# A change to a kernel

A Trainium2 kernel in Tile. Each change is traced through the code before it is run; then its result is given, and at the end why.

## The inputs

From the reference program:

~~~python
D_MODEL = 2048
BATCH = 1
SEQ = 256
DEPTH = 2
N_META = 16
N_A_LAYERS = DEPTH // 2
N_B_LAYERS = DEPTH - N_A_LAYERS
D_RNN = 5 * D_MODEL // 4
N_GATE_BLOCKS = 16
GATE_BLOCK = D_RNN // N_GATE_BLOCKS
CONV_WIDTH = 4
LRU_C = 8.0
HEAD_DIM = 128
N_DIFF_HEADS = D_MODEL // (2 * HEAD_DIM)
QK_WIDTH = 2 * N_DIFF_HEADS * HEAD_DIM
V_WIDTH = N_DIFF_HEADS * 2 * HEAD_DIM
D_FF = 4 * D_MODEL
ROPE_THETA = 10000.0
Q_BLOCK = 128
NORM_EPS = 1e-6
SUBLN_EPS = 1e-5
kernel_name = "yoco_rglru_diffattn_hybrid"
_drawn_inputs = setup_inputs
def setup_inputs(seed: int = 0) -> dict:
    key = jax.random.key(seed)
    ks = jax.random.split(key, 24)
    f32 = jnp.float32
    def nrm(k, shape, fan_in):
        return jax.random.normal(k, shape, f32) * (fan_in ** -0.5)
    def gain(k, shape):
        return 1.0 + 0.05 * jax.random.normal(k, shape, f32)
    u = jax.random.uniform(ks[10], (N_A_LAYERS, D_RNN), f32, minval=0.9, maxval=0.999)
    a0 = u ** (1.0 / LRU_C)
    a_lambda = jnp.log(a0) - jnp.log1p(-a0)
    return {
        "x": jax.random.normal(ks[0], (BATCH, SEQ, D_MODEL), f32),
        "meta_tokens": jax.random.normal(ks[1], (N_META, D_MODEL), f32),
        "a_norm_g": gain(ks[2], (N_A_LAYERS, D_MODEL)),
        "a_w_in": nrm(ks[3], (N_A_LAYERS, D_MODEL, 2 * D_RNN), D_MODEL),
        "a_conv_w": nrm(ks[4], (N_A_LAYERS, CONV_WIDTH, D_RNN), CONV_WIDTH),
        "a_conv_b": 0.02 * jax.random.normal(ks[5], (N_A_LAYERS, D_RNN), f32),
        "a_w_r": nrm(ks[6], (N_A_LAYERS, N_GATE_BLOCKS, GATE_BLOCK, GATE_BLOCK), GATE_BLOCK),
        "a_b_r": 0.02 * jax.random.normal(ks[7], (N_A_LAYERS, D_RNN), f32),
        "a_w_i": nrm(ks[8], (N_A_LAYERS, N_GATE_BLOCKS, GATE_BLOCK, GATE_BLOCK), GATE_BLOCK),
        "a_b_i": 0.02 * jax.random.normal(ks[9], (N_A_LAYERS, D_RNN), f32),
        "a_lambda": a_lambda,
        "a_w_out": nrm(ks[11], (N_A_LAYERS, D_RNN, D_MODEL), D_RNN),
        "kv_norm_g": gain(ks[12], (D_MODEL,)),
        "w_kv": nrm(ks[13], (D_MODEL, QK_WIDTH + V_WIDTH), D_MODEL),
        "b_norm_g": gain(ks[14], (N_B_LAYERS, D_MODEL)),
        "b_w_q": nrm(ks[15], (N_B_LAYERS, D_MODEL, QK_WIDTH), D_MODEL),
        "b_lambda": 0.1 * jax.random.normal(ks[16], (N_B_LAYERS, 4, HEAD_DIM), f32),
        "b_subln_g": gain(ks[17], (N_B_LAYERS, 2 * HEAD_DIM)),
        "b_w_o": nrm(ks[18], (N_B_LAYERS, V_WIDTH, D_MODEL), V_WIDTH),
        "mlp_norm_g": gain(ks[19], (DEPTH, D_MODEL)),
        "mlp_w1": nrm(ks[20], (DEPTH, D_MODEL, D_FF), D_MODEL),
        "mlp_w2": nrm(ks[21], (DEPTH, D_FF, D_MODEL), D_FF),
        "final_norm_g": gain(ks[22], (D_MODEL,)),
    }
def setup_inputs(seed=0):
    import zlib
    import numpy as np
    out = dict(_drawn_inputs(seed))
    spreads = {}
    factors = {'a_b_r': 8.0, 'a_b_i': 8.0, 'kv_norm_g': 2.716, 'b_norm_g': 6.325, 'b_subln_g': 3.041}
    for name, (base, spread) in spreads.items():
        noise = np.random.default_rng([zlib.crc32(name.encode()), seed]).standard_normal(out[name].shape)
        drawn = base * np.exp(spread * noise) if base else spread * noise
        out[name] = __import__('jax').numpy.asarray(drawn.astype(out[name].dtype))
    for name, factor in factors.items():
        out[name] = (out[name] * factor).astype(out[name].dtype)
    return out
~~~

## The kernel

This version passes the check below.

~~~python
import math
from contextlib import ExitStack
import numpy as np
import concourse.bass as bass
import concourse.tile as tile
from concourse import mybir
from concourse._compat import with_exitstack
from concourse.masks import make_identity
F32 = mybir.dt.float32
F32R = mybir.dt.float32r
AF = mybir.ActivationFunctionType
ALU = mybir.AluOpType
AX = mybir.AxisListType
PSUM = bass.MemoryType.PSUM
P = 128
D = 2048
SEQ = 256
NM = 16
T = NM + SEQ
KT = D // P
DR = 2560
RT = DR // P
FF = 8192
NH = 8
HD = 128
NG = 4
GW = NG * P
EPS = 1e-6
SUB_EPS = 1e-5
LAMBDA_INIT = 0.8 - 0.6 * math.exp(-0.3 * 1)
NEG = -1.0e30
FCH = 8
NF = FF // (FCH * P)
GELU_C = math.sqrt(2.0 / math.pi)
WBUFS = 3
AHEAD = 2
WARM = 10
GO = [0, 0, 1, 2, 3]
GN = [2, 3, 3, 3, 2]
GC = [0, 256, 640, 1024, 1408]
GWIDTH = 1664
@with_exitstack
def trunk(ctx: ExitStack, tc: tile.TileContext, a: dict, out: bass.AP):
    nc = tc.nc
    const = ctx.enter_context(tc.tile_pool(name="const", bufs=1))
    wp = ctx.enter_context(tc.tile_pool(name="wp", bufs=WBUFS))
    up = ctx.enter_context(tc.tile_pool(name="up", bufs=2 * KT))
    gps = ctx.enter_context(tc.tile_pool(name="gps", bufs=5, space=PSUM))
    mps = ctx.enter_context(tc.tile_pool(name="mps", bufs=3, space=PSUM))
    ctx.enter_context(tc.manual_schedule())
    def f32(ap):
        return ap.bitcast(F32)
    def act_tile(name):
        return up.tile([P, 2, T], F32R, tag="u", name=name)
    def acc_tile():
        return gps.tile([P, 512], F32, tag="acc", name="acc")
    def misc_tile():
        return mps.tile([P, 512], F32, tag="misc", name="misc")
    ones = const.tile([P, P], F32, name="ones")
    nc.gpsimd.memset(ones, 1.0)
    ident = const.tile([P, P], F32, name="ident")
    make_identity(nc, ident)
    eps = const.tile([P, 1], F32, name="eps")
    nc.gpsimd.memset(eps, EPS)
    sub_eps = const.tile([P, 1], F32, name="sub_eps")
    nc.gpsimd.memset(sub_eps, SUB_EPS)
    hT = const.tile([P, KT, T], F32, name="hT")
    rs = const.tile([P, T], F32, name="rs")
    ssum = const.tile([P, T], F32, name="ssum")
    cosr = const.tile([P, T], F32, name="cosr")
    sinr = const.tile([P, T], F32, name="sinr")
    sp = const.tile([P, 2, RT], F32, name="sp")
    par = [const.tile([P, P], F32, name=f"par{i}") for i in range(4)]
    stage = []
    where = {}
    rows = [0, 0, 0, 0]
    def param(s, name, src, n, queue=None):
        (queue or nc.gpsimd).dma_start(stage[s][rows[s] : rows[s] + n, :], src.rearrange("(r p) -> r p", p=P))
        where[name] = (s, rows[s])
        rows[s] += n
    def col(name, i=0):
        s, r = where[name]
        return par[s][:, r + i : r + i + 1]
    def cols(name, n, i=0):
        s, r = where[name]
        return par[s][:, r + i : r + i + n]
    def place_params(s):
        pt = misc_tile()
        nc.tensor.transpose(pt[:, : rows[s]], stage[s][: rows[s], :], ident[: rows[s], : rows[s]])
        nc.vector.tensor_copy(out=par[s][:, : rows[s]], in_=pt[:, : rows[s]])
    w_in, w_out, w_kv, w_q, w_o = a["a_w_in"][0], a["a_w_out"][0], a["w_kv"], a["b_w_q"][0], a["b_w_o"][0]
    w1s, w2s = [[a[name][i] for i in range(2)] for name in ("mlp_w1", "mlp_w2")]
    plan = []
    def plan_gemm(w, nk, k_base, n0):
        plan.extend((w, k_base + k0, n0) for k0 in range(0, nk, 4))
    def plan_mlp(layer):
        def first(f):
            for i in range(FCH // NG):
                plan_gemm(w1s[layer], KT, 0, f * FCH * P + i * GW)
        first(0)
        for f in range(NF):
            if f + 1 < NF:
                first(f + 1)
            for i in range(NG):
                plan_gemm(w2s[layer], FCH, f * FCH, i * GW)
    RNN_ORDER = (("x", 0), ("x", 1), ("g", 0), ("x", 2), ("g", 1), ("x", 3), ("g", 2), ("x", 4), ("g", 3), ("g", 4))
    for what, i in RNN_ORDER:
        plan_gemm(w_in, KT, 0, (DR if what == "x" else 0) + i * GW)
    for i in range(NG):
        plan_gemm(w_out, RT, 0, i * GW)
    plan_mlp(0)
    for i in range(NG):
        plan_gemm(w_q, KT, 0, i * GW)
    for i in range(NG):
        plan_gemm(w_kv, KT, 0, i * GW)
        plan_gemm(w_kv, KT, 0, D + i * GW)
    for i in range(NG):
        plan_gemm(w_o, KT, 0, i * GW)
    plan_mlp(1)
    loads, splits, used = [], [], [0]
    def load_next(parts=1):
        if len(loads) == len(plan):
            return
        w, k0, n0 = plan[len(loads)]
        wt = wp.tile([P, 4, GW], F32, tag="w", name="wt")
        for q in range(parts):
            lo, hi = q * 4 // parts, (q + 1) * 4 // parts
            nc.sync.dma_start(
                wt[:, lo:hi, :],
                w[(k0 + lo) * P : (k0 + hi) * P, n0 : n0 + GW].rearrange("(kt p) n -> p kt n", p=P),
            )
        loads.append(wt)
    def split_next():
        h = len(splits)
        if h == 2 * len(plan):
            return
        src = loads[h // 2][:, 2 * (h % 2) : 2 * (h % 2) + 2, :]
        wh = wp.tile([P, 2, GW], F32R, tag="wh", name="wh")
        wl = wp.tile([P, 2, GW], F32R, tag="wl", name="wl")
        nc.scalar.copy(out=wh, in_=src)
        nc.vector.tensor_tensor(out=wl, in0=src, in1=f32(wh), op=ALU.subtract)
        splits.append((wh, wl))
        if h % 2:
            load_next()
    def gemm(w, xs, n, k_base, n0, evac, side=()):
        accs = [acc_tile()[:, :n] for _ in range(NG)]
        nk = len(xs)
        for i in range(nk // 2):
            h = used[0]
            assert plan[h // 2][1:] == (k_base + 4 * (i // 2), n0) and plan[h // 2][0] is w
            while len(splits) < min(h + 1 + AHEAD, 2 * len(plan)):
                split_next()
            wh, wl = splits[h]
            used[0] += 1
            for j in range(NG):
                for kk in range(2):
                    k = 2 * i + kk
                    o = accs[j]
                    js = slice(j * P, (j + 1) * P)
                    x = xs[k]
                    nc.tensor.matmul(o, lhsT=wh[:, kk, js], rhs=x[:, 0, :n], start=k == 0, stop=False)
                    nc.tensor.matmul(o, lhsT=wh[:, kk, js], rhs=x[:, 1, :n], start=False, stop=False)
                    nc.tensor.matmul(o, lhsT=wl[:, kk, js], rhs=x[:, 0, :n], start=False, stop=k == nk - 1)
            if i < len(side):
                for f in side[i]:
                    f()
        evac(accs)
    def split_into(dsts, srcs, n):
        for dst, src in zip(dsts, srcs):
            nc.scalar.copy(out=dst[:, 0, :n], in_=src)
        for dst, src in zip(dsts, srcs):
            nc.vector.tensor_tensor(out=dst[:, 1, :n], in0=src, in1=f32(dst[:, 0, :n]), op=ALU.subtract)
    def scaled_inputs(ks, g, c0):
        n = T - c0
        us = [act_tile("u") for _ in ks]
        for u, k in zip(us, ks):
            nc.scalar.activation(out=u[:, 0, :n], in_=hT[:, k, c0:], func=AF.Copy, scale=col(g, k))
        for u, k in zip(us, ks):
            nc.vector.scalar_tensor_tensor(
                out=u[:, 1, :n], in0=hT[:, k, c0:], scalar=col(g, k), in1=f32(u[:, 0, :n]),
                op0=ALU.mult, op1=ALU.subtract,
            )
        return us
    def add_squares(pool, ks, c0):
        sqs = []
        for k in ks:
            sq = ssum if k == 0 else pool.tile([P, T], F32, tag="sq", name="sq", bufs=4)
            nc.scalar.activation(out=sq[:, c0:], in_=hT[:, k, c0:], func=AF.Square)
            sqs.append(sq)
        for k, sq in zip(ks, sqs):
            if k:
                nc.gpsimd.tensor_tensor(out=ssum[:, c0:], in0=ssum[:, c0:], in1=sq[:, c0:], op=ALU.add)
    def norm_scale(c0):
        pt = misc_tile()
        nc.tensor.matmul(pt[:, : T - c0], lhsT=ones, rhs=ssum[:, c0:], start=True, stop=True)
        nc.scalar.activation(out=rs[:, c0:], in_=pt[:, : T - c0], func=AF.Sqrt, scale=1.0 / D, bias=eps)
        nc.vector.reciprocal(out=rs[:, c0:], in_=rs[:, c0:])
    layer_a = ExitStack()
    gp = layer_a.enter_context(tc.tile_pool(name="gp", bufs=1))
    gstage = gp.tile([P, GWIDTH], F32, name="gstage")
    gh = gp.tile([P, GWIDTH], F32R, name="gh")
    gl = gp.tile([P, GWIDTH], F32R, name="gl")
    xps = [gp.tile([P, T + 3], F32, name=f"xp{i}") for i in range(4)]
    def load_gate(g, which):
        src = a[("a_w_r", "a_w_i")[which]][0]
        for b in range(4):
            lo = 160 * b
            while lo < 160 * (b + 1):
                i = lo // P
                hi = min(160 * (b + 1), (i + 1) * P)
                c = GC[i] + 160 * b - P * GO[i]
                nc.sync.dma_start(
                    gstage[lo - i * P : hi - i * P, c : c + 160], src[4 * g + b, lo - 160 * b : hi - 160 * b, :]
                )
                lo = hi
    with ExitStack() as ph:
        def row(name):
            return rp.tile([P, T], F32, tag="row", name=name, bufs=26)
        xr, xs, ge, gs, ys, gate, yt = {}, {}, {}, {}, {}, {}, []
        us = []
        inp = ExitStack()
        xin = inp.enter_context(tc.tile_pool(name="xin", bufs=4))
        tmp = inp.enter_context(tc.tile_pool(name="tmp0", bufs=1))
        stage += [tmp.tile([P, P], F32, name=f"stage{i}") for i in range(4)]
        sq = tmp.tile([P, 2, 4], F32, name="sq")
        nc.gpsimd.memset(gstage, 0.0)
        for xp in xps:
            nc.gpsimd.memset(xp[:, 0:3], 0.0)
        warm = misc_tile()
        for i in range(WARM):
            nc.tensor.matmul(warm[:, :P], lhsT=ones, rhs=ones, start=True, stop=True)
        param(3, "a_norm", a["a_norm_g"][0], KT, queue=nc.sync)
        xm = tmp.tile([NM, D], F32, name="xm")
        nc.sync.dma_start(xm, a["meta_tokens"])
        xts = []
        for c in range(KT // 4):
            cs = slice(c * GW, (c + 1) * GW)
            xt = xin.tile([P, 2, GW], F32, tag="xt", name="xt")
            nc.sync.dma_start(xt, a["x"][0][:, cs].rearrange("(t p) d -> p t d", p=P))
            xts.append(xt)
            if c == 0:
                load_next(parts=2)
        load_next()
        load_next()
        load_gate(0, 0)
        param(1, "conv_w", a["a_conv_w"][0].rearrange("j f -> (j f)"), 4 * RT)
        param(1, "conv_b", a["a_conv_b"][0], RT)
        param(1, "b_r", a["a_b_r"][0], RT)
        param(2, "b_i", a["a_b_i"][0], RT)
        param(2, "lam", a["a_lambda"][0], RT)
        param(0, "kv_norm", a["kv_norm_g"], KT)
        param(0, "b_norm", a["b_norm_g"][0], KT)
        param(0, "mlp0", a["mlp_norm_g"][0], KT)
        param(0, "mlp1", a["mlp_norm_g"][1], KT)
        param(0, "final", a["final_norm_g"], KT)
        param(0, "subln", a["b_subln_g"][0], 2)
        param(0, "b_lambda", a["b_lambda"][0].rearrange("i d -> (i d)"), 4)
        nc.gpsimd.dma_start(cosr, a["rope_cos"])
        nc.gpsimd.dma_start(sinr, a["rope_sin"])
        def turn_in(c):
            ks = range(4 * c, 4 * c + 4)
            pm = misc_tile()
            for j, k in enumerate(ks):
                nc.tensor.transpose(pm[:, j * P : j * P + NM], xm[:, k * P : (k + 1) * P], ident[:NM, :NM])
            nc.vector.tensor_copy(
                out=hT[:, 4 * c : 4 * c + 4, 0:NM], in_=pm.rearrange("p (j q) -> p j q", q=P)[:, :, :NM]
            )
            for t in range(2):
                pt = misc_tile()
                for j in range(4):
                    nc.tensor.transpose(pt[:, j * P : (j + 1) * P], xts[c][:, t, j * P : (j + 1) * P], ident)
                (nc.vector.tensor_copy, nc.scalar.copy)[t](
                    out=hT[:, 4 * c : 4 * c + 4, NM + t * P : NM + (t + 1) * P],
                    in_=pt.rearrange("p (j q) -> p j q", q=P),
                )
            us.extend(scaled_inputs(ks, "a_norm", 0))
        def token_squares(c):
            for t in range(2):
                junk = tmp.tile([P, GW], F32, tag="junk", name="junk", bufs=2)
                nc.scalar.activation(
                    out=junk, in_=xts[c][:, t, :], func=AF.Square, accum_out=sq[:, t, c : c + 1]
                )
        def first_scale():
            msq = tmp.tile([P, KT, NM], F32, name="msq")
            nc.scalar.activation(out=msq, in_=hT[:, :, 0:NM], func=AF.Square)
            ms = tmp.tile([P, NM], F32, name="ms")
            nc.vector.reduce_sum(out=ms, in_=msq.rearrange("p k t -> p t k"), axis=AX.X)
            one = tmp.tile([P, 2], F32, name="one")
            nc.vector.reduce_sum(out=one, in_=sq, axis=AX.X)
            pt = misc_tile()
            nc.tensor.matmul(pt[:, :NM], lhsT=ones, rhs=ms, start=True, stop=True)
            nc.scalar.activation(out=one, in_=one, func=AF.Sqrt, scale=1.0 / D, bias=eps)
            nc.scalar.activation(out=ms, in_=pt[:, :NM], func=AF.Sqrt, scale=1.0 / D, bias=eps)
            nc.vector.reciprocal(out=one, in_=one)
            nc.vector.reciprocal(out=rs[:, :NM], in_=ms)
            pt = misc_tile()
            for t in range(2):
                diag = tmp.tile([P, P], F32, name=f"diag{t}")
                nc.vector.tensor_scalar(
                    out=diag, in0=ident, scalar1=one[:, t : t + 1], scalar2=None, op0=ALU.mult
                )
                nc.tensor.matmul(pt[:, t * P : (t + 1) * P], lhsT=ones, rhs=diag, start=True, stop=True)
            nc.vector.tensor_copy(out=rs[:, NM:], in_=pt[:, :SEQ])
        def decay():
            lam = cols("lam", RT)
            lt = [rp.tile([P, RT], F32, name=f"lt{i}", bufs=1) for i in range(4)]
            nc.scalar.activation(out=lt[0], in_=lam, func=AF.Abs)
            nc.scalar.activation(out=lt[0], in_=lt[0], func=AF.Exp, scale=-1.0)
            nc.vector.tensor_scalar(out=lt[1], in0=lt[0], scalar1=2.0, scalar2=None, op0=ALU.add)
            nc.vector.reciprocal(out=lt[1], in_=lt[1])
            nc.vector.tensor_tensor(out=lt[1], in0=lt[0], in1=lt[1], op=ALU.mult)
            nc.vector.tensor_tensor(out=lt[2], in0=lt[1], in1=lt[1], op=ALU.mult)
            nc.vector.tensor_scalar(out=lt[3], in0=lt[2], scalar1=1.0 / 17, scalar2=None, op0=ALU.mult)
            for m in range(15, 1, -2):
                nc.vector.scalar_tensor_tensor(
                    out=lt[3], in0=lt[3], scalar=1.0 / m, in1=lt[2], op0=ALU.add, op1=ALU.mult
                )
            nc.vector.scalar_tensor_tensor(
                out=lt[3], in0=lt[3], scalar=1.0, in1=lt[1], op0=ALU.add, op1=ALU.mult
            )
            nc.vector.tensor_scalar(out=lt[0], in0=lam, scalar1=-1.0, scalar2=0.0, op0=ALU.mult, op1=ALU.max)
            nc.vector.scalar_tensor_tensor(
                out=lt[3], in0=lt[3], scalar=2.0, in1=lt[0], op0=ALU.mult, op1=ALU.add
            )
            nc.vector.tensor_scalar(out=sp[:, 0, :], in0=lt[3], scalar1=8.0, scalar2=None, op0=ALU.mult)
            nc.vector.tensor_scalar(out=sp[:, 1, :], in0=lt[3], scalar1=-8.0, scalar2=None, op0=ALU.mult)
        def evac_x(accs):
            for xp, acc in zip(xps, accs):
                nc.vector.tensor_tensor(out=xp[:, 3:], in0=acc, in1=rs, op=ALU.mult)
        def conv(base):
            for j in range(NG):
                t = base + j
                xr[t] = row("xr")
                nc.scalar.activation(
                    out=xr[t], in_=xps[j][:, 0:T], func=AF.Identity, scale=col("conv_w", t), bias=col("conv_b", t)
                )
            for j in range(NG):
                t = base + j
                for q in range(1, 4):
                    nc.vector.scalar_tensor_tensor(
                        out=xr[t], in0=xps[j][:, q : q + T], scalar=col("conv_w", q * RT + t), in1=xr[t],
                        op0=ALU.mult, op1=ALU.add,
                    )
        def split_x(ts):
            for t in ts:
                xs[t] = rp.tile([P, 2, T], F32R, tag="xs", name="xs", bufs=5)
            split_into([xs[t] for t in ts], [xr[t] for t in ts], T)
        def split_gate():
            nc.scalar.copy(out=gh, in_=gstage)
            nc.gpsimd.tensor_tensor(out=gl, in0=gstage, in1=f32(gh), op=ALU.subtract)
        def gates(g, which):
            bias = ("b_r", "b_i")[which]
            for j in range(5):
                pt = misc_tile()
                ins = [i for i in range(5) if GO[i] <= j < GO[i] + GN[i]]
                for i in ins:
                    c = GC[i] + (j - GO[i]) * P
                    x = xs[5 * g + i]
                    o = pt[:, :T]
                    nc.tensor.matmul(o, lhsT=gh[:, c : c + P], rhs=x[:, 0, :], start=i == ins[0], stop=False)
                    nc.tensor.matmul(o, lhsT=gh[:, c : c + P], rhs=x[:, 1, :], start=False, stop=False)
                    nc.tensor.matmul(o, lhsT=gl[:, c : c + P], rhs=x[:, 0, :], start=False, stop=i == ins[-1])
                s = row("gate")
                nc.scalar.activation(out=s, in_=pt[:, :T], func=AF.Sigmoid, bias=col(bias, 5 * g + j))
                gate[which, j] = s
        def gated_input(g):
            for j in range(5):
                nc.gpsimd.tensor_tensor(out=gate[1, j], in0=gate[1, j], in1=xr.pop(5 * g + j), op=ALU.mult)
        def powers(g, js):
            for j in js:
                t = 5 * g + j
                gate[2, j] = row("a")
                nc.scalar.activation(out=gate[2, j], in_=gate[0, j], func=AF.Exp, scale=sp[:, 1, t : t + 1])
                nc.scalar.activation(out=gate[0, j], in_=gate[0, j], func=AF.Tanh, scale=sp[:, 0, t : t + 1])
        def one_minus_square(js):
            a2 = {}
            for j in js:
                a2[j] = row("a2")
                nc.scalar.activation(out=a2[j], in_=gate[2, j], func=AF.Square)
            for j in js:
                nc.vector.scalar_tensor_tensor(
                    out=gate[0, j], in0=a2[j], scalar=1.0, in1=gate[0, j], op0=ALU.add, op1=ALU.mult
                )
        def roots():
            for j in range(5):
                nc.scalar.activation(out=gate[0, j], in_=gate[0, j], func=AF.Sqrt)
            for j in range(5):
                nc.gpsimd.tensor_tensor(out=gate[1, j], in0=gate[0, j], in1=gate[1, j], op=ALU.mult)
        def scan(g):
            for j in range(5):
                nc.vector.tensor_tensor_scan(
                    out=gate[0, j], data0=gate[2, j], data1=gate[1, j], initial=0.0, op0=ALU.mult, op1=ALU.add
                )
                ys[5 * g + j] = gate[0, j]
        def evac_g(base):
            def evac(accs):
                for j, acc in enumerate(accs):
                    ge[base + j] = row("ge")
                    nc.vector.tensor_tensor(out=ge[base + j], in0=acc, in1=rs, op=ALU.mult)
            return evac
        def gelu_in(base):
            for t in range(base, base + NG):
                gs[t] = row("gs")
                nc.scalar.activation(out=gs[t], in_=ge[t], func=AF.Square)
            for t in range(base, base + NG):
                nc.vector.tensor_scalar(
                    out=gs[t], in0=gs[t], scalar1=0.044715, scalar2=1.0, op0=ALU.mult, op1=ALU.add
                )
            for t in range(base, base + NG):
                nc.gpsimd.tensor_tensor(out=gs[t], in0=gs[t], in1=ge[t], op=ALU.mult)
        def gelu_out(base):
            for t in range(base, base + NG):
                nc.scalar.activation(out=gs[t], in_=gs[t], func=AF.Tanh, scale=GELU_C)
            for t in range(base, base + NG):
                nc.vector.scalar_tensor_tensor(
                    out=ge[t], in0=gs.pop(t), scalar=1.0, in1=ge[t], op0=ALU.add, op1=ALU.mult
                )
        def finish(upto):
            ts = range(len(yt), upto)
            for t in ts:
                nc.vector.scalar_tensor_tensor(
                    out=ge[t], in0=ys.pop(t), scalar=0.5, in1=ge[t], op0=ALU.mult, op1=ALU.mult
                )
            new = [act_tile("y") for _ in ts]
            split_into(new, [ge.pop(t) for t in ts], T)
            yt.extend(new)
        def do(f, *args):
            return lambda: f(*args)
        def gemm_x(i, side):
            gemm(w_in, us, T, 0, DR + i * GW, evac_x, side)
        def gemm_g(i, side):
            gemm(w_in, us, T, 0, i * GW, evac_g(NG * i), side)
        place_params(3)
        turn_in(0)
        us.extend([None] * 12)
        del us[4:]
        class Lazy(list):
            def __len__(self):
                return KT
        us = Lazy(us)
        gemm_x(0, [
            [do(turn_in, 1)], [], [do(turn_in, 2), do(token_squares, 0)], [do(token_squares, 1)],
            [do(turn_in, 3)], [do(token_squares, 2), do(place_params, 1)],
            [do(token_squares, 3), do(place_params, 2), do(place_params, 0)], [do(first_scale)],
        ])
        inp.close()
        rp = ph.enter_context(tc.tile_pool(name="rp", bufs=2))
        gemm_x(1, [
            [do(conv, 0)], [], [do(decay)], [], [do(split_x, range(0, 4))], [do(split_gate)],
            [do(load_gate, 0, 1)],
        ])
        for g in range(4):
            lo, hi = 5 * g, 5 * g + 5
            have = NG * (g + 1)
            last = g == 3
            if g:
                early = [do(split_x, range(lo, have))]
            else:
                early = []
            gemm_g(g, [
                [do(conv, have)], early, [], [do(split_x, range(have, hi))], [do(gates, g, 0)],
                [do(split_gate)], [] if last else [do(load_gate, g + 1, 0)], [do(gates, g, 1)],
            ])
            (gemm_g if last else gemm_x)(g + 1 if last else g + 2, [
                [do(gated_input, g), do(gelu_in, NG * g)], [do(gelu_out, NG * g)],
                [do(powers, g, range(0, 3))], [do(powers, g, range(3, 5)), do(one_minus_square, range(0, 3))],
                [do(one_minus_square, range(3, 5)), do(roots)], [] if last else [do(split_gate)],
                [do(scan, g)] + ([] if last else [do(load_gate, g + 1, 1)]),
                [do(finish, NG * (g + 1))],
            ])
        us = Lazy()
        def evac_h(base):
            def evac(accs):
                ks = range(base, base + NG)
                for k, acc in zip(ks, accs):
                    nc.vector.tensor_tensor(out=hT[:, k, :], in0=hT[:, k, :], in1=acc, op=ALU.add)
                us.extend(scaled_inputs(ks, "mlp0", 0))
                add_squares(rp, ks, 0)
            return evac
        yl = yt
        class LazyY:
            def __len__(self):
                return RT
            def __getitem__(self, i):
                return yl[i]
        for i in range(NG):
            gemm(w_out, LazyY(), T, 0, i * GW, evac_h(NG * i), [
                [do(gelu_in, 16)], [do(gelu_out, 16)], [do(finish, RT)],
            ] if i == 0 else ())
    layer_a.close()
    def mlp(layer, c0, us, evac_last):
        n = T - c0
        w1, w2 = w1s[layer], w2s[layer]
        with tc.tile_pool(name=f"mp{layer}", bufs=NG) as mp:
            def first(f):
                hid = []
                def evac(accs):
                    zs = [mp.tile([P, T], F32, tag="z", name="z")[:, :n] for _ in accs]
                    qs = [mp.tile([P, T], F32, tag="q", name="q")[:, :n] for _ in accs]
                    for z, acc in zip(zs, accs):
                        nc.vector.tensor_tensor(out=z, in0=acc, in1=rs[:, c0:], op=ALU.mult)
                    for z, q in zip(zs, qs):
                        nc.vector.scalar_tensor_tensor(out=q, in0=z, scalar=0.0, in1=z, op0=ALU.max, op1=ALU.mult)
                    hs = [act_tile("hid") for _ in accs]
                    split_into(hs, qs, n)
                    hid.extend(hs)
                for i in range(FCH // NG):
                    side = [[], [], [], [lambda: norm_scale(c0)]] if f == 0 and i == 0 else ()
                    gemm(w1, us, n, 0, f * FCH * P + i * GW, evac, side)
                return hid
            def second(f, hid):
                for i in range(NG):
                    def evac(accs):
                        ks = range(NG * i, NG * (i + 1))
                        for k, acc in zip(ks, accs):
                            h = hT[:, k, c0:]
                            nc.vector.tensor_tensor(out=h, in0=h, in1=acc, op=ALU.add)
                        if f == NF - 1:
                            evac_last(mp, ks)
                    gemm(w2, hid, n, f * FCH, i * GW, evac)
            pending = first(0)
            for f in range(NF):
                hid = pending
                if f + 1 < NF:
                    pending = first(f + 1)
                second(f, hid)
    uq = []
    def after_mlp0(mp, ks):
        uq.extend(scaled_inputs(ks, "b_norm", 0))
        add_squares(mp, ks, 0)
    mlp(0, 0, us, after_mlp0)
    with ExitStack() as ph:
        ap_ = ph.enter_context(tc.tile_pool(name="ap", bufs=2))
        identr = ap_.tile([P, P], F32R, name="identr", bufs=1)
        mask = ap_.tile([P, 2, 2, P], F32R, name="mask", bufs=1)
        msrc = ap_.tile([P, 2, P], F32, name="msrc", bufs=1)
        lp = ap_.tile([P, 2], F32, name="lp", bufs=1)
        nlam = ap_.tile([P, 1], F32, name="nlam", bufs=1)
        sg = ap_.tile([P, 2], F32, name="sg", bufs=1)
        def prepare():
            nc.gpsimd.memset(msrc, 0.0)
            nc.gpsimd.affine_select(
                out=msrc[:, 1, :], in_=msrc[:, 1, :], pattern=[[-1, P]], compare_op=ALU.is_ge, fill=NEG,
                base=0, channel_multiplier=1,
            )
            nc.vector.tensor_copy(out=identr, in_=ident)
            for b in range(2):
                nc.vector.tensor_copy(out=mask[:, 0, b, :], in_=msrc[:, 1, :])
                nc.vector.tensor_copy(out=mask[:, 1, b, :], in_=msrc[:, b, :])
            lv = cols("b_lambda", 4).rearrange("p (i j) -> p i j", j=2)
            nc.vector.tensor_tensor(out=lp, in0=lv[:, :, 0], in1=lv[:, :, 1], op=ALU.mult)
            pt = misc_tile()
            nc.tensor.matmul(pt[:, :2], lhsT=ones, rhs=lp, start=True, stop=True)
            nc.scalar.activation(out=lp, in_=pt[:, :2], func=AF.Exp)
            nc.vector.scalar_tensor_tensor(
                out=nlam, in0=lp[:, 1:2], scalar=-LAMBDA_INIT, in1=lp[:, 0:1], op0=ALU.add, op1=ALU.subtract
            )
            nc.vector.tensor_scalar(
                out=sg, in0=cols("subln", 2), scalar1=1.0 - LAMBDA_INIT, scalar2=None, op0=ALU.mult
            )
        def scale_rope():
            norm_scale(0)
            nc.vector.tensor_tensor(out=cosr, in0=cosr, in1=rs, op=ALU.mult)
            nc.vector.tensor_tensor(out=sinr, in0=sinr, in1=rs, op=ALU.mult)
        def rope(dsts, accs, c0):
            n = T - c0
            t1s = [ap_.tile([P, T], F32, tag="rt", name="rt", bufs=4)[:, :n] for _ in accs]
            for dst, acc, t1 in zip(dsts, accs, t1s):
                nc.vector.tensor_tensor(out=t1[0:64], in0=acc[64:128], in1=sinr[64:128, c0:], op=ALU.mult)
                nc.vector.tensor_tensor(out=t1[64:128], in0=acc[0:64], in1=sinr[0:64, c0:], op=ALU.mult)
                nc.vector.tensor_tensor(out=dst, in0=acc, in1=cosr[:, c0:], op=ALU.mult)
            for dst, t1 in zip(dsts, t1s):
                nc.gpsimd.tensor_tensor(out=dst, in0=dst, in1=t1, op=ALU.add)
        qt, uk = {}, Lazy()
        for i in range(NG):
            def evac_q(accs):
                qs = [ap_.tile([P, SEQ], F32, tag="q", name="q", bufs=KT) for _ in accs]
                rope(qs, accs, NM)
                for j, q in enumerate(qs):
                    qt[NG * i + j] = q
            def more_uk(i=i):
                uk.extend(scaled_inputs(range(NG * i, NG * (i + 1)), "kv_norm", 0))
            side = [[], [], [more_uk], [scale_rope] if i == 0 else [], [], [prepare] if i == 1 else []]
            gemm(w_q, [u[:, :, NM:] for u in uq], SEQ, 0, i * GW, evac_q, side)
        def scores(h, kt, b, st):
            e = NM + (b + 1) * P
            scale = 1.0 / math.sqrt(HD)
            sm = ap_.tile([P, 4], F32, tag="sm", name="sm", bufs=4)
            if b == 0:
                both = misc_tile()[:, : 2 * e].rearrange("p (c q) -> p c q", c=2)
                ps = [both[:, 0, :], both[:, 1, :]]
            else:
                ps = [misc_tile()[:, :e] for c in range(2)]
            for c in range(2):
                nc.tensor.matmul(
                    ps[c], lhsT=qt[2 * h + c][:, b * P : (b + 1) * P], rhs=kt[2 * h + c][:, :e],
                    start=b == 1 or c == 0, stop=False,
                )
                if b == 1:
                    nc.tensor.matmul(ps[c][:, NM:], lhsT=identr, rhs=mask[:, 1], start=False, stop=True)
            if b == 0:
                nc.tensor.matmul(both[:, :, NM:], lhsT=identr, rhs=mask[:, 0], start=False, stop=True)
                nc.vector.reduce_max(out=sm[:, 0:2], in_=both, axis=AX.X)
            else:
                for c in range(2):
                    nc.vector.reduce_max(out=sm[:, c : c + 1], in_=ps[c], axis=AX.X)
            nc.vector.tensor_scalar(out=sm[:, 0:2], in0=sm[:, 0:2], scalar1=-scale, scalar2=None, op0=ALU.mult)
            pr = []
            for c in range(2):
                p = ap_.tile([P, T], F32, tag="p", name="p", bufs=6)
                nc.scalar.activation(
                    out=p[:, :e], in_=ps[c], func=AF.Exp, scale=scale, bias=sm[:, c : c + 1],
                    accum_out=sm[:, 2 + c : 3 + c],
                )
                pr.append(p)
            st[h, b] = pr, sm
        def blend(h, b, st):
            e = NM + (b + 1) * P
            pr, sm = st[h, b]
            nc.vector.reciprocal(out=sm[:, 2:4], in_=sm[:, 2:4])
            nc.vector.tensor_tensor(out=sm[:, 3:4], in0=sm[:, 3:4], in1=nlam, op=ALU.mult)
            nc.scalar.activation(out=pr[0][:, :e], in_=pr[0][:, :e], func=AF.Copy, scale=sm[:, 2:3])
            nc.vector.scalar_tensor_tensor(
                out=pr[0][:, :e], in0=pr[1][:, :e], scalar=sm[:, 3:4], in1=pr[0][:, :e],
                op0=ALU.mult, op1=ALU.add,
            )
        def turn(h, b, st, at):
            if b == 0:
                at[h] = (
                    ap_.tile([NM, SEQ], F32, tag="atm", name="atm"),
                    ap_.tile([P, SEQ], F32, tag="at0", name="at0"),
                    ap_.tile([P, P], F32, tag="at1", name="at1"),
                )
            p = st[h, b][0][0]
            bs = slice(b * P, (b + 1) * P)
            tp = misc_tile()
            nc.tensor.transpose(tp[:NM, 0:P], p[:, 0:NM], ident)
            nc.tensor.transpose(tp[:, P : 2 * P], p[:, NM : NM + P], ident)
            if b:
                nc.tensor.transpose(tp[:, 2 * P : 3 * P], p[:, NM + P : T], ident)
            nc.scalar.copy(out=at[h][0][:, bs], in_=tp[:NM, 0:P])
            nc.scalar.copy(out=at[h][1][:, bs], in_=tp[:, P : 2 * P])
            if b:
                nc.scalar.copy(out=at[h][2], in_=tp[:, 2 * P : 3 * P])
        def place_v(j, vt, vs3):
            tp = misc_tile()
            nc.tensor.transpose(tp[:NM, 0:P], vt[j][:, 0:NM], ident)
            nc.tensor.transpose(tp[:, P : 2 * P], vt[j][:, NM : NM + P], ident)
            nc.tensor.transpose(tp[:, 2 * P : 3 * P], vt[j][:, NM + P : T], ident)
            js = slice(j * P, (j + 1) * P)
            nc.scalar.copy(out=vs3[0][:, js], in_=tp[:NM, 0:P])
            nc.scalar.copy(out=vs3[1][:, js], in_=tp[:, P : 2 * P])
            nc.scalar.copy(out=vs3[2][:, js], in_=tp[:, 2 * P : 3 * P])
        def weigh(h, at, vs3, st):
            vm, v0, v1 = vs3
            atm, at0, at1 = at[h]
            po = misc_tile().rearrange("p (v q) -> p v q", v=2)
            for v in range(2):
                c = 2 * (h % 2) + v
                vs = slice(c * P, (c + 1) * P)
                nc.tensor.matmul(po[:, v, :], lhsT=vm[:, vs], rhs=atm, start=v == 0, stop=False)
                nc.tensor.matmul(po[:, v, :], lhsT=v0[:, vs], rhs=at0, start=False, stop=False)
                nc.tensor.matmul(po[:, v, P:], lhsT=v1[:, vs], rhs=at1, start=False, stop=v == 1)
            sq = ap_.tile([P, 2, SEQ], F32, tag="osq", name="osq")
            nc.scalar.activation(out=sq, in_=po, func=AF.Square)
            nc.vector.tensor_tensor(out=sq[:, 0, :], in0=sq[:, 0, :], in1=sq[:, 1, :], op=ALU.add)
            st[h] = po, sq
        def sub_norm(h, st):
            po, sq = st[h]
            ss = misc_tile()
            nc.tensor.matmul(ss[:, :SEQ], lhsT=ones, rhs=sq[:, 0, :], start=True, stop=True)
            ro = ap_.tile([P, SEQ], F32, tag="ro", name="ro")
            nc.scalar.activation(out=ro, in_=ss[:, :SEQ], func=AF.Sqrt, scale=1.0 / (2 * HD), bias=sub_eps)
            nc.vector.reciprocal(out=ro, in_=ro)
            ofs = []
            for v in range(2):
                of = ap_.tile([P, SEQ], F32, tag="of", name="of")
                nc.vector.scalar_tensor_tensor(
                    out=of, in0=po[:, v, :], scalar=sg[:, v : v + 1], in1=ro, op0=ALU.mult, op1=ALU.mult
                )
                ofs.append(of)
            os_ = [act_tile("o") for v in range(2)]
            split_into(os_, ofs, SEQ)
            ot.extend(os_)
        ot = Lazy()
        after_v = ()
        for pair in range(NH // 2):
            kt, vt, st, at = {}, {}, {}, {}
            def evac_k(accs):
                ks = [ap_.tile([P, T], F32, tag="k", name="k", bufs=6) for _ in accs]
                rope(ks, accs, 0)
                for j, k in enumerate(ks):
                    kt[NG * pair + j] = k
            def evac_v(accs):
                for j, acc in enumerate(accs):
                    vt[j] = ap_.tile([P, T], F32, tag="vt", name="vt", bufs=4)
                    nc.vector.tensor_tensor(out=vt[j], in0=acc, in1=rs, op=ALU.mult)
            gemm(w_kv, uk, T, 0, pair * GW, evac_k, after_v)
            h0, h1 = 2 * pair, 2 * pair + 1
            gemm(w_kv, uk, T, 0, D + pair * GW, evac_v, [
                [], [do(scores, h0, kt, 0, st)], [do(blend, h0, 0, st), do(scores, h0, kt, 1, st)],
                [do(turn, h0, 0, st, at), do(blend, h0, 1, st), do(scores, h1, kt, 0, st)],
                [do(turn, h0, 1, st, at), do(blend, h1, 0, st), do(scores, h1, kt, 1, st)],
                [do(turn, h1, 0, st, at), do(blend, h1, 1, st)], [do(turn, h1, 1, st, at)],
            ])
            vs3 = (
                ap_.tile([NM, GW], F32, tag="vm", name="vm", bufs=1),
                ap_.tile([P, GW], F32, tag="v0", name="v0", bufs=1),
                ap_.tile([P, GW], F32, tag="v1", name="v1", bufs=1),
            )
            after_v = [
                [do(place_v, 0, vt, vs3), do(place_v, 1, vt, vs3)], [do(place_v, 2, vt, vs3), do(place_v, 3, vt, vs3)],
                [do(weigh, h0, at, vs3, st)], [do(weigh, h1, at, vs3, st), do(sub_norm, h0, st)],
                [do(sub_norm, h1, st)],
            ]
        us = Lazy()
        for i in range(NG):
            def evac_o(accs):
                ks = range(NG * i, NG * (i + 1))
                for k, acc in zip(ks, accs):
                    h = hT[:, k, NM:]
                    nc.vector.tensor_tensor(out=h, in0=h, in1=acc, op=ALU.add)
                us.extend(scaled_inputs(ks, "mlp1", NM))
                add_squares(ap_, ks, NM)
            gemm(w_o, ot, SEQ, 0, i * GW, evac_o, after_v if i == 0 else ())
    with tc.tile_pool(name="fp", bufs=1) as fp:
        osb = fp.tile([P, 2, D], F32, name="osb")
        def after_mlp1(mp, ks):
            fs = []
            for k in ks:
                f = mp.tile([P, T], F32, tag="z", name="f")
                nc.scalar.activation(out=f[:, :SEQ], in_=hT[:, k, NM:], func=AF.Copy, scale=col("final", k))
                fs.append(f)
            add_squares(mp, ks, NM)
            for k, f in zip(ks, fs):
                tp = misc_tile()
                for t in range(2):
                    nc.tensor.transpose(tp[:, t * P : (t + 1) * P], f[:, t * P : (t + 1) * P], ident)
                nc.vector.tensor_copy(
                    out=osb[:, :, k * P : (k + 1) * P], in_=tp[:, : 2 * P].rearrange("p (t q) -> p t q", t=2)
                )
        mlp(1, NM, us, after_mlp1)
        rt = fp.tile([P, 2], F32, name="rt")
        pt = misc_tile()
        for t in range(2):
            nc.tensor.matmul(
                pt[:, 2 * t : 2 * t + 2], lhsT=ssum[:, NM + t * P : NM + (t + 1) * P], rhs=ones[:, 0:2],
                start=True, stop=True,
            )
        nc.scalar.activation(
            out=rt, in_=pt[:, 0:4].rearrange("p (t i) -> p t i", i=2)[:, :, 0], func=AF.Sqrt,
            scale=1.0 / D, bias=eps,
        )
        nc.vector.reciprocal(out=rt, in_=rt)
        for c in range(2):
            for t in range(2):
                cs = slice(c * D // 2, (c + 1) * D // 2)
                if t == 0:
                    nc.vector.tensor_scalar_mul(osb[:, t, cs], osb[:, t, cs], rt[:, t : t + 1])
                else:
                    nc.scalar.activation(out=osb[:, t, cs], in_=osb[:, t, cs], func=AF.Copy, scale=rt[:, t : t + 1])
                nc.sync.dma_start(out[0][t * P : (t + 1) * P, cs], osb[:, t, cs])
def _rope_tables():
    freq = np.arange(0, HD, 2, dtype=np.float32) / np.float32(HD)
    inv = (np.float32(1.0) / (np.float32(10000.0) ** freq)).astype(np.float32)
    ang = inv[:, None] * np.arange(T, dtype=np.float32)[None, :]
    cos, sin = np.cos(ang).astype(np.float32), np.sin(ang).astype(np.float32)
    return np.concatenate([cos, cos]), np.concatenate([sin, -sin])
_INS = [
    "x", "meta_tokens", "a_norm_g", "a_w_in", "a_conv_w", "a_conv_b", "a_w_r", "a_b_r", "a_w_i", "a_b_i",
    "a_lambda", "a_w_out", "kv_norm_g", "w_kv", "b_norm_g", "b_w_q", "b_lambda", "b_subln_g", "b_w_o",
    "mlp_norm_g", "mlp_w1", "mlp_w2", "final_norm_g",
]
def kernel(**inputs):
    import concourse.bacc as bacc
    from concourse.bass_utils import run_bass_kernel_spmd
    nc = bacc.Bacc("TRN2", target_bir_lowering=False, num_devices=1)
    given = {name: np.ascontiguousarray(inputs[name]) for name in _INS}
    given["rope_cos"], given["rope_sin"] = _rope_tables()
    arrays, args = {}, {}
    for name, v in given.items():
        arrays[f"in_{name}"] = v
        args[name] = nc.dram_tensor(f"in_{name}", v.shape, mybir.dt.from_np(v.dtype), kind="ExternalInput").ap()
    out = nc.dram_tensor("out_0", (1, SEQ, D), F32, kind="ExternalOutput").ap()
    with tile.TileContext(nc) as tc:
        trunk(tc, args, out)
    r = run_bass_kernel_spmd(nc, [arrays], core_ids=[0])
    return r.results[0]["out_0"]
~~~

## The check

Each version is built for the chip and then run in the instruction-level simulator with its race detector on. The run must end, and the outputs must be finite and agree with the reference within bounds. A version can fail by a data race, a semaphore race, a deadlock, NaN or inf, wrong values, a read of memory that it has not written, or a refusal by the build. The simulator fills memory that was never written with NaN and refuses most reads of bytes that still belong to an earlier tile. Tile gives a tile its slot at its first write; tiles of one tag take their slots in the order in which the code first writes them, while other ready work may be reordered; a deadlock over slots is found when the kernel is built. The race detector takes semaphore waits and drains, with what follows from them, as order. Queue order serves between TensorE's matmuls and transposes, except in the row-tile case below; on another engine it does not order a compute instruction's write after an earlier compute instruction's read, whatever the distance. It also counts as data races, when nothing orders them, two engines on one PSUM bank and 32-partition quadrant, reads included; two matmuls from different row tiles of one tiling mode into one bank and quadrant; and two Pool instructions in which different Q7 cores both read or both write the same 16 partitions, the cores being counted from each operand's start partition. A wait on an engine's compute instruction covers its earlier compute instructions. Most reads of SBUF or PSUM bytes last written under another tensor's name are refused, padding included.

## Change 1, to the kernel above

~~~diff
--- before.py
+++ after.py
@@ -142,7 +142,7 @@
         splits.append((wh, wl))
         if h % 2:
             load_next()
-    def gemm(w, xs, n, k_base, n0, evac, side=()):
+    def gemm(w, xs, n, k_base, n0, evac, side=(), late=False):
         accs = [acc_tile()[:, :n] for _ in range(NG)]
         nk = len(xs)
         for i in range(nk // 2):
@@ -161,10 +161,13 @@
                     nc.tensor.matmul(o, lhsT=wh[:, kk, js], rhs=x[:, 0, :n], start=k == 0, stop=False)
                     nc.tensor.matmul(o, lhsT=wh[:, kk, js], rhs=x[:, 1, :n], start=False, stop=False)
                     nc.tensor.matmul(o, lhsT=wl[:, kk, js], rhs=x[:, 0, :n], start=False, stop=k == nk - 1)
+            if i == nk // 2 - 1 and not late:
+                evac(accs)
             if i < len(side):
                 for f in side[i]:
                     f()
-        evac(accs)
+        if late:
+            evac(accs)
     def split_into(dsts, srcs, n):
         for dst, src in zip(dsts, srcs):
             nc.scalar.copy(out=dst[:, 0, :n], in_=src)
@@ -280,27 +283,30 @@
                 nc.scalar.activation(
                     out=junk, in_=xts[c][:, t, :], func=AF.Square, accum_out=sq[:, t, c : c + 1]
                 )
+        msq = tmp.tile([P, KT, NM], F32, name="msq")
+        ms = tmp.tile([P, NM], F32, name="ms")
+        one = tmp.tile([P, 2], F32, name="one")
+        diag = tmp.tile([P, 2, P], F32, name="diag")
         def first_scale():
-            msq = tmp.tile([P, KT, NM], F32, name="msq")
             nc.scalar.activation(out=msq, in_=hT[:, :, 0:NM], func=AF.Square)
-            ms = tmp.tile([P, NM], F32, name="ms")
+            nc.vector.reduce_sum(out=one, in_=sq, axis=AX.X)
             nc.vector.reduce_sum(out=ms, in_=msq.rearrange("p k t -> p t k"), axis=AX.X)
-            one = tmp.tile([P, 2], F32, name="one")
-            nc.vector.reduce_sum(out=one, in_=sq, axis=AX.X)
+            nc.scalar.activation(out=one, in_=one, func=AF.Sqrt, scale=1.0 / D, bias=eps)
+            nc.vector.reciprocal(out=one, in_=one)
+            for t in range(2):
+                nc.vector.tensor_scalar(
+                    out=diag[:, t, :], in0=ident, scalar1=one[:, t : t + 1], scalar2=None, op0=ALU.mult
+                )
+        def spread_scale():
             pt = misc_tile()
-            nc.tensor.matmul(pt[:, :NM], lhsT=ones, rhs=ms, start=True, stop=True)
-            nc.scalar.activation(out=one, in_=one, func=AF.Sqrt, scale=1.0 / D, bias=eps)
+            nc.tensor.matmul(pt[:, :NM], lhsT=ones, rhs=ms, start=True, stop=False)
+            for t in range(2):
+                nc.tensor.matmul(
+                    pt[:, NM + t * P : NM + (t + 1) * P], lhsT=ones, rhs=diag[:, t, :], start=False, stop=t == 1
+                )
             nc.scalar.activation(out=ms, in_=pt[:, :NM], func=AF.Sqrt, scale=1.0 / D, bias=eps)
-            nc.vector.reciprocal(out=one, in_=one)
+            nc.vector.tensor_copy(out=rs[:, NM:], in_=pt[:, NM:T])
             nc.vector.reciprocal(out=rs[:, :NM], in_=ms)
-            pt = misc_tile()
-            for t in range(2):
-                diag = tmp.tile([P, P], F32, name=f"diag{t}")
-                nc.vector.tensor_scalar(
-                    out=diag, in0=ident, scalar1=one[:, t : t + 1], scalar2=None, op0=ALU.mult
-                )
-                nc.tensor.matmul(pt[:, t * P : (t + 1) * P], lhsT=ones, rhs=diag, start=True, stop=True)
-            nc.vector.tensor_copy(out=rs[:, NM:], in_=pt[:, :SEQ])
         def decay():
             lam = cols("lam", RT)
             lt = [rp.tile([P, RT], F32, name=f"lt{i}", bufs=1) for i in range(4)]
@@ -327,14 +333,14 @@
         def evac_x(accs):
             for xp, acc in zip(xps, accs):
                 nc.vector.tensor_tensor(out=xp[:, 3:], in0=acc, in1=rs, op=ALU.mult)
-        def conv(base):
-            for j in range(NG):
+        def conv(base, js):
+            for j in js:
                 t = base + j
                 xr[t] = row("xr")
                 nc.scalar.activation(
                     out=xr[t], in_=xps[j][:, 0:T], func=AF.Identity, scale=col("conv_w", t), bias=col("conv_b", t)
                 )
-            for j in range(NG):
+            for j in js:
                 t = base + j
                 for q in range(1, 4):
                     nc.vector.scalar_tensor_tensor(
@@ -426,8 +432,8 @@
             yt.extend(new)
         def do(f, *args):
             return lambda: f(*args)
-        def gemm_x(i, side):
-            gemm(w_in, us, T, 0, DR + i * GW, evac_x, side)
+        def gemm_x(i, side, **how):
+            gemm(w_in, us, T, 0, DR + i * GW, evac_x, side, **how)
         def gemm_g(i, side):
             gemm(w_in, us, T, 0, i * GW, evac_g(NG * i), side)
         place_params(3)
@@ -439,34 +445,34 @@
                 return KT
         us = Lazy(us)
         gemm_x(0, [
-            [do(turn_in, 1)], [], [do(turn_in, 2), do(token_squares, 0)], [do(token_squares, 1)],
-            [do(turn_in, 3)], [do(token_squares, 2), do(place_params, 1)],
-            [do(token_squares, 3), do(place_params, 2), do(place_params, 0)], [do(first_scale)],
-        ])
+            [do(turn_in, 1)], [do(token_squares, 0)], [do(turn_in, 2)], [do(token_squares, 1)],
+            [do(turn_in, 3), do(token_squares, 2)], [do(token_squares, 3)],
+            [do(first_scale), do(place_params, 1)], [do(spread_scale)],
+        ], late=True)
+        place_params(2)
+        place_params(0)
         inp.close()
         rp = ph.enter_context(tc.tile_pool(name="rp", bufs=2))
+        A, B = range(0, 2), range(2, 4)
         gemm_x(1, [
-            [do(conv, 0)], [], [do(decay)], [], [do(split_x, range(0, 4))], [do(split_gate)],
+            [do(conv, 0, A)], [do(conv, 0, B)], [do(decay)], [do(split_gate)], [do(split_x, range(0, 4))],
             [do(load_gate, 0, 1)],
         ])
         for g in range(4):
             lo, hi = 5 * g, 5 * g + 5
             have = NG * (g + 1)
             last = g == 3
-            if g:
-                early = [do(split_x, range(lo, have))]
-            else:
-                early = []
             gemm_g(g, [
-                [do(conv, have)], early, [], [do(split_x, range(have, hi))], [do(gates, g, 0)],
-                [do(split_gate)], [] if last else [do(load_gate, g + 1, 0)], [do(gates, g, 1)],
+                [do(conv, have, A)], [do(conv, have, B)], [do(split_x, range(lo, have))] if g else [],
+                [do(split_x, range(have, hi))], [do(gates, g, 0)] + ([do(finish, have - 6)] if g else []),
+                [do(split_gate)] + ([do(finish, have - 4)] if g else []),
+                [] if last else [do(load_gate, g + 1, 0)], [do(gates, g, 1)],
             ])
             (gemm_g if last else gemm_x)(g + 1 if last else g + 2, [
                 [do(gated_input, g), do(gelu_in, NG * g)], [do(gelu_out, NG * g)],
                 [do(powers, g, range(0, 3))], [do(powers, g, range(3, 5)), do(one_minus_square, range(0, 3))],
                 [do(one_minus_square, range(3, 5)), do(roots)], [] if last else [do(split_gate)],
                 [do(scan, g)] + ([] if last else [do(load_gate, g + 1, 1)]),
-                [do(finish, NG * (g + 1))],
             ])
         us = Lazy()
         def evac_h(base):
@@ -485,7 +491,7 @@
                 return yl[i]
         for i in range(NG):
             gemm(w_out, LazyY(), T, 0, i * GW, evac_h(NG * i), [
-                [do(gelu_in, 16)], [do(gelu_out, 16)], [do(finish, RT)],
+                [do(gelu_in, 16), do(finish, 14)], [do(gelu_out, 16), do(finish, 16)], [do(finish, 18)], [do(finish, RT)],
             ] if i == 0 else ())
     layer_a.close()
     def mlp(layer, c0, us, evac_last):
~~~

### Trace

1. The hunks, in order.
- `gemm`: new `late`; `evac(accs)` is traced before `side[i]` of the last trip unless `late`. Touches tag `acc` (5 banks) and all `evac` outputs.
- `first_scale` is split; `msq`, `ms`, `one`, `diag` [P,2,P] are declared once in `tmp0`; `spread_scale` uses one `misc` bank for three matmuls.
- `conv` takes `js`; tag `row` (26 slots), `xps`.
- `gemm_x` forwards `late`.
- `gemm_x(0)`: side lists reordered, `late=True`; `place_params(2)`, `place_params(0)` follow it.
- `gemm_x(1)` and the `g` loop: `conv` in halves, `finish` moved into the next `gemm_g`; tags `row`, `xs` (5), `u` (32).
- `w_out` GEMM: `finish` 14, 16, 18, 20 at sides 0 to 3.

2. Which GEMMs have side work on the last trip? With `nk`=16 that is index 7. `gemm_x(0)` has it and is `late`, so `evac_x` reads `rs` after `spread_scale` writes it. `gemm_g(g)` has `gates(g,1)` at index 7; `evac_g` now comes first, and it reads only `acc` and `rs`. The second GEMM's list now ends at index 6. The attention lists end at 6 or earlier, `w_out` runs 10 trips with 4 sides, the MLP `first` side ends at 3, and `second` has none. Only `gemm_g` changes order.

3. Are the inputs of `gemm_x(0)` ready? Trip i reads `xs[2i]`, `xs[2i+1]`. `turn_in(1)` after trip 0 serves trip 2, `turn_in(2)` after trip 2 serves trip 4, `turn_in(3)` after trip 4 serves trip 6. `turn_in` is called inside the block after `us = Lazy(us)`, so it extends the list that the GEMM reads. `token_squares` 0 to 3 fill `sq[:, t, c]` by side 5; `first_scale` at side 6 reads `sq` and all of `hT[:, :, 0:NM]`. Both are complete by then.

4. Does `spread_scale` accumulate onto stale data? The first matmul has `start=True`, 128 output partitions, columns 0:16. The Trainium skill ("PSUM — Partial Sum Buffer") states that `first_mm` clears the written-bits of the whole bank on the quadrants written, and that a later matmul without it overwrites where the bit is clear. Columns 16:144 and 144:272 therefore overwrite; 272 fits in 512. The same page says matmuls complete in program order. `ones` times `diag[:, t, :]` gives `one[q, t]` in column q, as before. The ScalarE read `pt[:, :NM]` and the VectorE read `pt[:, NM:T]` share a bank; they lie in one tile, and Tile serializes same-bank accesses of two engines within a tile. The overwrite of `ms` follows the matmul's read through tile tracking. `rs` columns 0:16 and 16:272 are both written.

5. Parameters. `par[1]` is placed at side 6, before `conv`. `par[2]` is placed before `decay` in `gemm_x(1)`, `par[0]` before `evac_h`. Both read `stage` before `inp.close()`. Space: `diag` has the 1 KiB of the two old tiles; no pool grows.

6. Gate staging order: `load_gate(0,0)`, `split_gate` (side 3 of `gemm_x(1)`), `load_gate(0,1)` (side 5), `gates(0,0)` (side 4), `split_gate` (side 5), `load_gate(1,0)` (6), `gates(0,1)` (7), `split_gate` (side 5 of the next GEMM), `load_gate(1,1)` (6). Each `gates` sees its own matrix in `gh`, `gl`.

7. `xps` and `xs`. `conv(have, A/B)` runs at sides 0 and 1 of the GEMM after the `evac_x` that filled `xps`, before the next `evac_x`. For g=1, `split_x(5..7)` at side 2 and `split_x(8..9)` at side 3 need `xr8`, `xr9` from side 0; the five `xs` slots were freed by `gates(0,1)`. For g=3 it is `xs15`, then 16..19. No overlap of groups.

8. `finish` keys. g=1: `finish(2)`, `finish(4)` need `ys0..3` (scan 0) and `ge0..3` (`gelu_out(0)`). g=2: 6, 8; g=3: 10, 12, with `ys10`, `ys11` from scan 2. `w_out`: `finish(14)` at side 0 uses `ge12`, `ge13` from `gelu_out(12)`; `finish(18)` at side 2 follows `gelu_out(16)` at side 1. Trip 6 first reads `yl[12]`, trip 9 `yl[19]`; all exist after side 3. Tag `u`: at `finish(12)` 16+12=28 of 32; the 16 inputs are released after `gemm_g(4)`.

9. Does `row` exceed 26 live tiles? Releases are counted at the last traced access.
- g=0: `xr0..7` 8, gates r 13, `ge0..3` 17, gates i 22. `gated_input` frees 5: 17; `gs` 21, back to 17. `powers` 20, 22; `a2` three: 25, back to 22, then 24, 22. Scan frees 10: 12 (`xr5..7`, `ge0..3`, `ys0..4`).
- g=1: conv 16, gates 21, `finish` 17, 13, `ge` 17, gates 22. Then 17; `powers` 22, peak 25; after scan 12 (`xr10`, `xr11`, `ys4..9`, `ge4..7`).
- g=2: 16, 21, 17, 13, 17, 22; 17, 22, peak 25; after scan 12 (`xr15`, `ys8..14`, `ge8..11`).
- g=3: 16, 21, 17, 13, 17, 22; `gated_input` frees `xr15..19`: 17; peak 25; after scan 12 (`ys12..19`, `ge12..15`); `evac_g(16)` 16; `gelu_in(16)` 20.

The maximum is 25.

10. Is a slot taken in rotation, so that a long-lived tile blocks the tile 26 later? Numbering for g=0: `xr0..7` 1–8, r 9–13, `ge` 14–17, i 18–22, `gs` 23–26, `a` 27–31, `a2` 32–36. Under rotation number 32 would need `xr5`'s slot, which lives until `gated_input(1)`. In the passing code `xr5` is also 6 and number 32 also precedes `gated_input(1)`, so rotation would have deadlocked there; slots come from the free pool, and the count of step 9 governs.

11. Can the moved `evac_g` close a cycle? Its four `ge` writes need slots at 13 live, freed for g=1 to 3 by `finish` traced earlier. It releases four `acc` banks sooner, and `gates(g,1)` uses `misc`. In `gates`, five `misc` tiles pass through 3 banks, each freed by its Sigmoid, which needs a `row` slot: 18 to 22. At the end of `gemm_x(0)`, `place_params(1)`, `spread_scale`, `place_params(2)`, `place_params(0)` each free their bank by a copy traced directly after. No semaphore is written by hand; Tile places the waits for moved and merged blocks.

12. Weighing. No certain fault was found: keys, order and slot counts close. The riskiest new access is the pair of `start=False` matmuls in `spread_scale`, closed by `nc.tensor.matmul(pt[:, :NM], lhsT=ones, rhs=ms, start=True, stop=False)`. Next is the `row` peak of 25 against `bufs=26`, which `tc.manual_schedule()` meets in traced order; what that call does is not printed. The forecast is a pass.

Verdict before the run: it passes the check (chance of passing: 85 in 100).

### Result

The version passed the check.

## Why change 1 passed

A near version read memory that it had not written, or went out of bounds:

~~~text
RuntimeError: Attempt to read data for sbuf tensor rs_84 (id: 11) accessed memory that's uninitialized
~~~

From that version to this one:

~~~diff
--- before.py
+++ after.py
@@ -143,5 +143,5 @@
         if h % 2:
             load_next()
-    def gemm(w, xs, n, k_base, n0, evac, side=()):
+    def gemm(w, xs, n, k_base, n0, evac, side=(), late=False):
         accs = [acc_tile()[:, :n] for _ in range(NG)]
         nk = len(xs)
@@ -162,9 +162,11 @@
                     nc.tensor.matmul(o, lhsT=wh[:, kk, js], rhs=x[:, 1, :n], start=False, stop=False)
                     nc.tensor.matmul(o, lhsT=wl[:, kk, js], rhs=x[:, 0, :n], start=False, stop=k == nk - 1)
-            if i == nk // 2 - 1:
+            if i == nk // 2 - 1 and not late:
                 evac(accs)
             if i < len(side):
                 for f in side[i]:
                     f()
+        if late:
+            evac(accs)
     def split_into(dsts, srcs, n):
         for dst, src in zip(dsts, srcs):
@@ -282,25 +284,28 @@
                     out=junk, in_=xts[c][:, t, :], func=AF.Square, accum_out=sq[:, t, c : c + 1]
                 )
+        msq = tmp.tile([P, KT, NM], F32, name="msq")
+        ms = tmp.tile([P, NM], F32, name="ms")
+        one = tmp.tile([P, 2], F32, name="one")
+        diag = tmp.tile([P, 2, P], F32, name="diag")
         def first_scale():
-            msq = tmp.tile([P, KT, NM], F32, name="msq")
             nc.scalar.activation(out=msq, in_=hT[:, :, 0:NM], func=AF.Square)
-            ms = tmp.tile([P, NM], F32, name="ms")
+            nc.vector.reduce_sum(out=one, in_=sq, axis=AX.X)
             nc.vector.reduce_sum(out=ms, in_=msq.rearrange("p k t -> p t k"), axis=AX.X)
-            one = tmp.tile([P, 2], F32, name="one")
-            nc.vector.reduce_sum(out=one, in_=sq, axis=AX.X)
+            nc.scalar.activation(out=one, in_=one, func=AF.Sqrt, scale=1.0 / D, bias=eps)
+            nc.vector.reciprocal(out=one, in_=one)
+            for t in range(2):
+                nc.vector.tensor_scalar(
+                    out=diag[:, t, :], in0=ident, scalar1=one[:, t : t + 1], scalar2=None, op0=ALU.mult
+                )
+        def spread_scale():
             pt = misc_tile()
-            nc.tensor.matmul(pt[:, :NM], lhsT=ones, rhs=ms, start=True, stop=True)
-            nc.scalar.activation(out=one, in_=one, func=AF.Sqrt, scale=1.0 / D, bias=eps)
+            nc.tensor.matmul(pt[:, :NM], lhsT=ones, rhs=ms, start=True, stop=False)
+            for t in range(2):
+                nc.tensor.matmul(
+                    pt[:, NM + t * P : NM + (t + 1) * P], lhsT=ones, rhs=diag[:, t, :], start=False, stop=t == 1
+                )
             nc.scalar.activation(out=ms, in_=pt[:, :NM], func=AF.Sqrt, scale=1.0 / D, bias=eps)
-            nc.vector.reciprocal(out=one, in_=one)
+            nc.vector.tensor_copy(out=rs[:, NM:], in_=pt[:, NM:T])
             nc.vector.reciprocal(out=rs[:, :NM], in_=ms)
-            pt = misc_tile()
-            for t in range(2):
-                diag = tmp.tile([P, P], F32, name=f"diag{t}")
-                nc.vector.tensor_scalar(
-                    out=diag, in0=ident, scalar1=one[:, t : t + 1], scalar2=None, op0=ALU.mult
-                )
-                nc.tensor.matmul(pt[:, t * P : (t + 1) * P], lhsT=ones, rhs=diag, start=True, stop=True)
-            nc.vector.tensor_copy(out=rs[:, NM:], in_=pt[:, :SEQ])
         def decay():
             lam = cols("lam", RT)
@@ -428,6 +433,6 @@
         def do(f, *args):
             return lambda: f(*args)
-        def gemm_x(i, side):
-            gemm(w_in, us, T, 0, DR + i * GW, evac_x, side)
+        def gemm_x(i, side, **how):
+            gemm(w_in, us, T, 0, DR + i * GW, evac_x, side, **how)
         def gemm_g(i, side):
             gemm(w_in, us, T, 0, i * GW, evac_g(NG * i), side)
@@ -441,8 +446,10 @@
         us = Lazy(us)
         gemm_x(0, [
-            [do(turn_in, 1)], [], [do(turn_in, 2), do(token_squares, 0)], [do(token_squares, 1)],
-            [do(turn_in, 3)], [do(token_squares, 2), do(place_params, 1)],
-            [do(token_squares, 3), do(place_params, 2), do(place_params, 0)], [do(first_scale)],
-        ])
+            [do(turn_in, 1)], [do(token_squares, 0)], [do(turn_in, 2)], [do(token_squares, 1)],
+            [do(turn_in, 3), do(token_squares, 2)], [do(token_squares, 3)],
+            [do(first_scale), do(place_params, 1)], [do(spread_scale)],
+        ], late=True)
+        place_params(2)
+        place_params(0)
         inp.close()
         rp = ph.enter_context(tc.tile_pool(name="rp", bufs=2))
~~~

The easiest place to break was the first read of `rs`. The change traces `evac(accs)` ahead of the last trip's side work. With `nk` = 16 there are 8 trips, and in `gemm_x(0)` side 7 is `[do(spread_scale)]`, which holds the first writes: `out=rs[:, NM:]` (columns 16:272) and `out=rs[:, :NM]` (columns 0:16). That GEMM's evacuation, `evac_x`, reads `in1=rs`.

The deciding rule comes from the code: a read must be traced after the write that it depends on. `late=True`, forwarded through `**how`, makes `if i == nk // 2 - 1 and not late` skip the early call, and `if late: evac(accs)` runs it after side 7. The original kernel had the same protection from `evac(accs)` standing after the loop.

The near version had `if i == nk // 2 - 1: evac(accs)` with no exception and `[do(first_scale)]`, then the writer of `rs`, at side 7. Its `evac_x` therefore came before any write of `rs`. The message names `rs_84` as uninitialized but not the reader; in that version's code the four `tensor_tensor` calls of `evac_x` in `gemm_x(0)` are the only reads of `rs` traced before its first write. On a chip that order would likely scale `xps` by stale bytes (not run). The simulator pass settles nothing about the chip.

The trace in hindsight. Step 2 decided it: `gemm_x(0)` "is `late`, so `evac_x` reads `rs` after `spread_scale` writes it". Step 12 named the `start=False` matmuls as the riskiest access; the near version's run failed on the read of `rs`, which step 12 did not list. Step 10 inferred free-pool allocation from the passing kernel, steps 4 and 11 relied on waits that Tile places, and step 12 relied on the unprinted `tc.manual_schedule()`. The result settles, for the build and the simulator only, that the `row` peak of 25 fits 26 slots without deadlock and that the shared `misc` bank in `spread_scale` neither races nor accumulates onto stale data.

To carry over. When a shared GEMM helper moves its evacuation ahead of the last trip's side work, list every call whose side list reaches the last trip, and check whether that side work holds the first write of a tile that the evacuation reads.
